# A change to a kernel

A Trainium2 kernel in Tile. Each change is traced through the code before it is run; then its result is given, and at the end why.

## The inputs

From the reference program:

~~~python
D_MODEL = 1024
BATCH = 1
SEQ = 1024
DEPTH = 1
FOX_HEADS = 8
FOX_HEAD_DIM = 64
FOX_WIDTH = FOX_HEADS * FOX_HEAD_DIM
RET_HEADS = 4
RET_HEAD_DIM = 128
RET_WIDTH = RET_HEADS * RET_HEAD_DIM
MIX_WIDTH = FOX_WIDTH + RET_WIDTH
D_FF = 4 * D_MODEL
Q_BLOCK = 128
RET_CHUNK = 128
ROPE_BASE = 10000.0
EPS = 1e-6
N_MOD = 6
IN_COLS = 4 * FOX_WIDTH + FOX_HEADS + 4 * RET_WIDTH
kernel_name = "hybrid_fox_retention_adaln_block"
_drawn_inputs = setup_inputs
def setup_inputs(seed: int = 0) -> dict:
    key = jax.random.key(seed)
    ks = jax.random.split(key, 16)
    nrm = jax.random.normal
    f32 = jnp.float32
    return {
        "x": nrm(ks[0], (BATCH, SEQ, D_MODEL), f32),
        "c": nrm(ks[1], (BATCH, D_MODEL), f32),
        "w_ada": nrm(ks[2], (DEPTH, D_MODEL, N_MOD * D_MODEL), f32) * (0.5 * D_MODEL ** -0.5),
        "b_ada": nrm(ks[3], (DEPTH, N_MOD * D_MODEL), f32) * 0.02,
        "w_in": nrm(ks[4], (DEPTH, D_MODEL, IN_COLS), f32) * D_MODEL ** -0.5,
        "b_forget": 2.0 + 0.5 * nrm(ks[5], (DEPTH, FOX_HEADS), f32),
        "q_norm_gain": 1.0 + 0.05 * nrm(ks[6], (DEPTH, FOX_HEAD_DIM), f32),
        "k_norm_gain": 1.0 + 0.05 * nrm(ks[7], (DEPTH, FOX_HEAD_DIM), f32),
        "fox_out_gain": 1.0 + 0.05 * nrm(ks[8], (DEPTH, FOX_HEADS, FOX_HEAD_DIM), f32),
        "ret_out_gain": 1.0 + 0.05 * nrm(ks[9], (DEPTH, RET_HEADS, RET_HEAD_DIM), f32),
        "w_out": nrm(ks[10], (DEPTH, MIX_WIDTH, D_MODEL), f32) * MIX_WIDTH ** -0.5,
        "w_mlp_in": nrm(ks[11], (DEPTH, D_MODEL, D_FF), f32) * D_MODEL ** -0.5,
        "w_mlp_out": nrm(ks[12], (DEPTH, D_FF, D_MODEL), f32) * D_FF ** -0.5,
    }
def setup_inputs(seed=0):
    import zlib
    import numpy as np
    out = dict(_drawn_inputs(seed))
    spreads = {}
    factors = {'b_forget': 2.821,
     'q_norm_gain': 8.0,
     'k_norm_gain': 8.0,
     'fox_out_gain': 8.0,
     'ret_out_gain': 8.0}
    for name, (base, spread) in spreads.items():
        noise = np.random.default_rng([zlib.crc32(name.encode()), seed]).standard_normal(out[name].shape)
        drawn = base * np.exp(spread * noise) if base else spread * noise
        out[name] = __import__('jax').numpy.asarray(drawn.astype(out[name].dtype))
    for name, factor in factors.items():
        out[name] = (out[name] * factor).astype(out[name].dtype)
    return out
~~~

## The kernel

This version passes the check below. Parts that the changes do not touch are left out, as marked.

~~~python
import math
from contextlib import ExitStack
import numpy as np
import concourse.bass as bass
import concourse.tile as tile
from concourse import mybir
from concourse.masks import make_identity
from concourse._compat import with_exitstack
F32 = mybir.dt.float32
F32R = mybir.dt.float32r
AF = mybir.ActivationFunctionType
ALU = mybir.AluOpType
AX = mybir.AxisListType
PSUM = bass.MemoryType.PSUM
DRAM = bass.MemoryType.DRAM
P = 128
S = 1024
D = 1024
NT = S // P
NK = D // P
FH, FD = 8, 64
RH, RD = 4, 128
FW = FH * FD
RW = RH * RD
DFF = 4 * D
EPS = 1e-6
OFF_FL = 4 * FW
OFF_R = OFF_FL + FH
CH = 512
NEG = -3.0e38
GAMMA = [1.0 - 2.0 ** (-5.0 - h) for h in range(RH)]
def _log1p_coefs(deg=10):
    k = np.arange(200)
    node = 0.5 + 0.5 * np.cos(np.pi * (k + 0.5) / 200)
    p = np.polynomial.chebyshev.Chebyshev.fit(node, np.log1p(node) / node, deg, domain=[0, 1])
    return [float(v) for v in p.convert(kind=np.polynomial.Polynomial).coef]
# ... lines 37 to 56 left out
):
    nc = tc.nc
    V, A, G, T, Q = nc.vector, nc.scalar, nc.gpsimd, nc.tensor, nc.sync
    cp = ctx.enter_context(tc.tile_pool(name="cp", bufs=1))
    wp = ctx.enter_context(tc.tile_pool(name="wp", bufs=1))
    dp = ctx.enter_context(tc.tile_pool(name="dp", bufs=1, space=DRAM))
    def tagged(tag, bufs):
        def make(shape, name, dt=F32):
            return wp.tile(shape, dt, tag=tag, name=name, bufs=bufs)
        return make
    s8 = tagged("s8", 18)
    mr = tagged("mr", 2)
# ... lines 69 to 73 left out
    def f32(ap):
        return ap.bitcast(F32)
    ident = cp.tile([P, P], F32, name="ident")
    make_identity(nc, ident)
    tri = cp.tile([P, P], F32, name="tri")
    G.memset(tri, 1.0)
    G.affine_select(out=tri, in_=tri, compare_op=ALU.is_ge, fill=0.0, base=0, pattern=[[1, P]], channel_multiplier=-1)
    sm = cp.tile([P, 210], F32, name="sm")
    used = [0]
    def cols(n):
        used[0] += n
        return sm[:, used[0] - n : used[0]]
# ... lines 86 to 94 left out
    def mod(m, k):
        return mcol[:, 8 * m + k : 8 * m + k + 1]
    rows_d = dp.tile([2, D], F32, name="rows_d")
    z_d = dp.tile([FH, S], F32, name="z_d")
    lf_d = dp.tile([FH, S], F32, name="lf_d")
    nc_d = dp.tile([FH, S], F32, name="nc_d")
    gf_d = dp.tile([S, FW], F32, name="gf_d")
    mixr_d = dp.tile([NT // 2, P, 4 * CH], F32, name="mixr_d")
    x2_d = [dp.tile([P, 2 * D], F32, name=f"x2_d{n}") for n in range(4)]
    u_d = [[dp.tile([P, 4 * CH], F32, name=f"u_d{q}{n}") for n in range(4)] for q in range(4)]
    wd_d = [[dp.tile([P, 4 * CH], F32, name=f"wd_d{q}{n}") for n in range(4)] for q in range(4)]
    def rsqrt_(ap, n):
        G.tensor_tensor(ap, ap, mhalf.to_broadcast([P, n]), op=ALU.pow)
    def split_w(raw_ap, h_ap, l_ap, eng=V):
        A.copy(h_ap, raw_ap)
        return eng.tensor_tensor(l_ap, raw_ap, f32(h_ap), op=ALU.subtract)
    px = ctx.enter_context(tc.tile_pool(name="px", bufs=1, space=PSUM))
    pT = ctx.enter_context(tc.tile_pool(name="pT", bufs=2, space=PSUM))
    pA = ctx.enter_context(tc.tile_pool(name="pA", bufs=1, space=PSUM))
    p1 = ExitStack()
    pb = p1.enter_context(tc.tile_pool(name="pb", bufs=4, space=PSUM))
    def xbank(name):
        return px.tile([P, CH], F32, tag="x", name=name)
    def bank(name):
        return pb.tile([P, CH], F32, tag="b", name=name)
    def tbank(name):
        return pT.tile([P, CH], F32, tag="T", name=name)
    def abank(name):
        return pA.tile([P, CH], F32, tag="A", name=name)
    turn = [tbank, tbank, abank]
    def rbank(name):
        turn.append(turn.pop(0))
        return turn[-1](name)
# ... lines 128 to 132 left out
    def load_ada_m(k):
        ada_m[k] = s8([P, 8, 2, P], f"wam{k}")
        for m in range(2):
            Q.dma_start(ada_m[k][:, :, m, :], wada_v[:, :, m * D + k * P : m * D + (k + 1) * P])
# ... lines 137 to 139 left out
    def load_x(g):
        xg[g] = s8([P, 2, D], f"x{g}")
        for i in range(2):
            Q.dma_start(xg[g][:, i, :], x_v[g][:, i, :])
    def load_first_w():
        wr = raw([P, 2, CH], "wr_first")
        Q.dma_start(wr, win_v[:, 0:2, OFF_R + 3 * RW : OFF_R + 4 * RW])
        early.append(wr)
# ... lines 148 to 155 left out
    V.tensor_tensor(c_act, c_act, c_sb, op=ALU.mult)
# ... lines 157 to 161 left out
    def ada_sum(w):
        for j in range(2):
            V.tensor_scalar(w[:, j], w[:, j], c_act[:, j : j + 1], None, op0=ALU.mult)
        for j in range(2, 8):
            a = w[:, j % 2]
            V.scalar_tensor_tensor(a, w[:, j], c_act[:, j : j + 1], a, op0=ALU.mult, op1=ALU.add)
    def ada_cols(w, ms, k, n):
        ps = xbank(f"mps{ms[0]}_{k}")
        for i, m in enumerate(ms):
            for j in range(n):
                T.matmul(ps[:, i : i + 1], w[:, j, i, :], ones, start=(j == 0), stop=(j == n - 1))
        for i, m in enumerate(ms):
            V.tensor_tensor(mod(m, k), ps[:, i : i + 1], bT[:, 8 * m + k : 8 * m + k + 1], op=ALU.add)
    def ada_stages(m, k, n):
        w = (mr if n > 1 else ra)([P, 8, n * P], f"wa{m}_{k}")
        def load():
            at = m * D + k * P
            tc.keep_in_program_order(A.dma_start(w, wada_v[:, :, at : at + n * P]))
        def sums():
            tc.keep_in_program_order(V.tensor_scalar(w[:, 0], w[:, 0], c_act[:, 0:1], None, op0=ALU.mult))
            for j in range(1, 8):
                V.scalar_tensor_tensor(w[:, 0], w[:, j], c_act[:, j : j + 1], w[:, 0], op0=ALU.mult, op1=ALU.add)
        def cols_():
            ps = xbank(f"mps{m}_{k}")
            for i in range(n):
                T.matmul(ps[:, i : i + 1], w[:, 0, i * P : (i + 1) * P], ones, start=True, stop=True)
            at = slice(8 * m + k, 8 * m + k + n)
            V.tensor_tensor(mcol[:, at], ps[:, 0:n], bT[:, at], op=ALU.add)
        return load, sums, cols_
    def norm_x(t):
        xt = xg[t // 2][:, t % 2, :]
        rr = r_x[:, t : t + 1]
        A.activation(ra([P, D], f"xsq{t}"), xt, AF.Square, accum_out=rr)
        V.tensor_scalar(rr, rr, 1.0 / D, EPS, op0=ALU.mult, op1=ALU.add)
        rsqrt_(rr, 1)
        V.tensor_scalar(xt, xt, rr, None, op0=ALU.mult)
    hT = {}
    def make_hT(k, half):
# ... lines 200 to 208 left out
        for dst in (h32, ht[:, 0, hs]):
            A.activation(dst, tp, AF.Identity, bias=mod(0, k), scale=mod(1, k))
        V.tensor_tensor(ht[:, 1, hs], h32, f32(ht[:, 0, hs]), op=ALU.subtract)
    def load_win(k, col, name):
        wr = raw([P, 2, CH], f"wr_{name}_{k}")
        Q.dma_start(wr, win_v[:, k : k + 2, col : col + CH])
        return wr
# ... lines 216 to 235 left out
    def proj_block(name, col, evac, hook=None):
        for half in range(2):
            proj_group(name, col, half, evac, hook)
    def copy_out(t, dst, src):
        if t % 2 == 0:
            A.copy(dst, src)
        else:
            V.tensor_copy(dst, src)
    nat = {}
    def nat_tile(name, t):
        if (name, t // 4) not in nat:
            nat[name, t // 4] = s8([P, 4, CH], f"{name}{t // 4}")
        return nat[name, t // 4][:, t % 4, :]
    fox = {}
    def fox_tile(name, n):
        if (name, n) not in fox:
            fox[name, n] = s8([P, 2, NT, P], f"{name}{n}")
        return fox[name, n]
    def fox_pair_of(name, pr):
        return fox[name, pr // 2][:, pr % 2]
# ... lines 256 to 275 left out
    def evac_rope(name):
        def go(t, ps):
# ... lines 278 to 292 left out
            G.tensor_tensor(as_, dv, cs[:, t, 64:128].unsqueeze(1).to_broadcast([P, 2 * RH, 64]), op=ALU.mult)
            V.tensor_tensor(dv[:, 0::2, :], ac[:, 0::2, :], as_[:, 1::2, :], op=ALU.subtract)
            V.tensor_tensor(dv[:, 1::2, :], as_[:, 0::2, :], ac[:, 1::2, :], op=ALU.add)
        return go
    def pinned(dst, src):
        tc.keep_in_program_order(Q.dma_start(dst, src))
    def load_gain(g):
        t = f4([P, CH], f"gain_{g.tensor.name}")
        Q.dma_start(t, g.partition_broadcast(P))
        return t
    def evac_rg(t, ps):
        d = nat_tile("gr", t)
        A.activation(d, ps, AF.Sigmoid)
        V.tensor_tensor(d, ps, d, op=ALU.mult)
        G.tensor_tensor(d, d, tabs["ret"], op=ALU.mult)
    def evac_og(t, ps):
        sg = t2([P, CH], f"sgf{t}")
        A.activation(sg, ps, AF.Sigmoid)
        G.tensor_tensor(sg, sg, tabs["fox"], op=ALU.mult)
        Q.dma_start(gf_d[t * P : (t + 1) * P, :], sg)
    def forget_logits():
# ... lines 314 to 318 left out
        V.tensor_copy(wf, wfr)
        V.tensor_tensor(wf[:, :, 32:40], wfr[:, :, 0:8], f32(wf[:, :, 0:8]), op=ALU.subtract)
        zz = s8([P, 2, S], "zz")
        z, zl = zz[:, 0, :], zz[:, 1, :]
# ... lines 323 to 331 left out
    def log_gates():
        W = S // 16
# ... lines 334 to 337 left out
        V.tensor_scalar(zz, zz, 0.0, None, op0=ALU.min)
# ... lines 339 to 344 left out
        G.tensor_tensor(p_, p_, e, op=ALU.mult)
        G.tensor_tensor(p_, zz, p_, op=ALU.subtract)
        Q.dma_start(lf_d.rearrange("h (a w) -> (h a) w", w=W), p_)
    def forget_cumsum():
        cc = s8([P, 2, S], "cc")
        Q.dma_start(cc[:FH, 0, :], lf_d)
        V.tensor_tensor_scan(
            cc[:FH, 1, :], ones[:FH, :].to_broadcast([FH, S]), cc[:FH, 0, :], 0.0, op0=ALU.mult, op1=ALU.subtract
        )
        Q.dma_start(nc_d, cc[:FH, 1, :])
    mix_ret = {}
    def retention():
        st = None
        for ch in range(NT):
# ... lines 359 to 420 left out
            A.copy(mx[:, 0, :], mp)
            V.tensor_tensor(mx[:, 1, :], mp, f32(mx[:, 0, :]), op=ALU.subtract)
            if ch % 2:
                Q.dma_start(mixr_d[ch // 2], f32(mix_ret[ch // 2].rearrange("p c m e -> p (c m e)")))
# ... lines 425 to 428 left out
    def plan(at, n, d_sum, d_col):
        m, k = cols_left[0]
        del cols_left[:n]
        stages = []
        def begin():
            stages.extend(ada_stages(m, k, n))
            stages[0]()
        todo[at].append(begin)
        todo[at + d_sum].append(lambda: stages[1]())
        todo[at + d_col].insert(0, lambda: stages[2]())
    for n in range(10):
        plan(4 * n, 2, 4, 7)
# ... lines 441 to 444 left out
    def ada_hook(k):
        for step in todo.pop(0) if todo else ():
            step()
    def ret_hook(n):
        def go(k):
            ada_hook(k)
            for _ in range(n):
                next(ret, None)
        return go
    def ahead(stage):
        def go(k):
            if k == 0:
                stage(0)
            if k + 1 < NK:
                stage(k + 1)
        return go
    def first_stage(k):
        if k + 4 < NK:
            load_ada_m(k + 4)
        if k in (4, 5):
            load_x(k - 2)
        if k == 6:
            tabs["ret"] = load_gain(ret_gain)
        ada_sum(ada_m[k])
        V.tensor_tensor(ada_m[k][:, 0], ada_m[k][:, 0], ada_m[k][:, 1], op=ALU.add)
        ada_cols(ada_m[k], [0, 1], k, 1)
        make_hT(k, 0)
# ... lines 472 to 474 left out
    for t in range(4, NT):
        norm_x(t)
    proj_group("rg", OFF_R + 3 * RW, 1, evac_rg, ahead(lambda k: make_hT(k, 1)))
    pinned(rc, rconst)
    for r in range(2):
# ... lines 480 to 491 left out
    def evac_rv(t, ps):
        copy_out(t, nat_tile("rv", t), ps)
# ... lines 494 to 501 left out
    ROWS = ((lo, hi), (hi, lo))
# ... lines 503 to 508 left out
    def prep_pair(pr):
        klt, kt, qt, wh = (s8([P, 2, S], f"{name}{pr}", dt) for name, dt in (("kl", F32R), ("kt", F32R), ("qt", F32R), ("wh", F32)))
        split = {}
        def part(name, half):
            if half:
                if name == "fk":
# ... lines 515 to 522 left out
            if name == "fk":
                A.copy(hd[:, hs], tp)
                V.tensor_tensor(rest[:, hs], tp, f32(hd[:, hs]), op=ALU.subtract)
            else:
                A.activation(hd[:, hs], tp, AF.Identity, scale=qkg)
                V.scalar_tensor_tensor(rest[:, hs], tp, qkg, f32(hd[:, hs]), op0=ALU.mult, op1=ALU.subtract)
            if half:
                return
# ... lines 531 to 539 left out
            for n in range(2):
                Q.dma_start(wh[:, n, :], nc_d[2 * pr + n, :].partition_broadcast(P))
        return (klt, kt, qt, wh), [lambda name=name, half=half: part(name, half) for name in ("fk", "fq") for half in (1, 0)]
    def first_pair(pr):
        klt, kt, qt, wh = (s8([P, 2, S], f"{name}{pr}", dt) for name, dt in (("kl", F32R), ("kt", F32R), ("qt", F32R), ("wh", F32)))
        rests = []
        for n in range(2):
            Q.dma_start(wh[:, n, :], nc_d[2 * pr + n, :].partition_broadcast(P))
        def part(name, half):
            tp = rbank(f"{name}p{pr}{half}")
            for i in range(4):
                T.transpose(tp[:, i * P : (i + 1) * P], fox_pair_of(name, pr)[:, half * 4 + i, :], ident)
            hs = slice(half * CH, (half + 1) * CH)
            if name == "fk":
                for n, (own, _) in enumerate(ROWS):
                    A.copy(kt[own, n, hs], tp[own, :])
                for n, (own, _) in enumerate(ROWS):
                    V.tensor_tensor(klt[own, n, hs], tp[own, :], f32(kt[own, n, hs]), op=ALU.subtract)
            else:
                if half:
# ... lines 560 to 562 left out
                for n, (own, _) in enumerate(ROWS):
                    V.scalar_tensor_tensor(
                        rests[0][own, hs], tp[own, :], qkg[own, :], f32(qt[own, n, hs]), op0=ALU.mult, op1=ALU.subtract
                    )
            if half:
                return
            for n, (own, oth) in enumerate(ROWS):
# ... lines 570 to 572 left out
                else:
                    Q.dma_start(f32(qt[oth, n, :]), f32(rests[0][own, :]))
        return (klt, kt, qt, wh), [lambda name=name, half=half: part(name, half) for name in ("fk", "fq") for half in (1, 0)]
    for _ in ret:
        pass
    parts = []
    def prep_hook(k):
        nonlocal ops
        ada_hook(k)
        if k == 0:
            ops, made = first_pair(0)
            parts.extend(made)
        elif k % 2 == 0:
            parts.pop(0)()
# ... lines 587 to 590 left out
    for n, m in enumerate((2, 5)):
# ... lines 592 to 595 left out
        Q.dma_start(rows_d[n, :].rearrange("(k p) -> k p", p=P), gs)
    for part in parts:
        part()
    p1.close()
    p2 = ExitStack()
    pS = p2.enter_context(tc.tile_pool(name="pS", bufs=2, space=PSUM))
    pV = p2.enter_context(tc.tile_pool(name="pV", bufs=2, space=PSUM))
    turn2 = [tbank, lambda name: pV.tile([P, CH], F32, tag="V", name=name)]
    def score_units(pr, i, ops, den, ps):
        klt, kt, qt, wh = ops
        W = (i + 1) * P
        dg = slice(i * P, W)
        mcs = [(nm2[n][:, i : i + 1], ma2[n][:, i % 4 : i % 4 + 1]) for n in range(2)]
        def unit(c0):
# ... lines 610 to 615 left out
            sp = [pS.tile([P, CH], F32, tag="S", name=f"S{pr}{n}{i}{c0}")[:, : c_.stop - c0] for n in range(2)]
# ... lines 617 to 629 left out
            def exps():
                for n in range(2):
                    A.activation(
                        ps[n][:, :W], ps[n][:, :W], AF.Exp, bias=mcs[n][0], scale=-1.0,
                        accum_out=den[:, 2 * i + n : 2 * i + n + 1],
                    )
            return exps
        return [lambda c0=c0: unit(c0) for c0 in range(0, W, CH)]
    def value_unit(pr, gg, ps, av, j2):
        js = (j2, j2 + 1)
        pts = {}
        def turned():
            for j in js:
                i0 = max(j - 2 * gg, 0)
                tp = turn2[j2 // 2 % 2](f"pt{pr}{gg}{j}").rearrange("p (n q) -> p n q", n=2)
                for n in range(2):
                    for i in range(i0, 2):
                        T.transpose(tp[:, n, i * P : (i + 1) * P], ps[i][n][:, j * P : (j + 1) * P], ident)
                pts[j] = r2([P, 2, 2 * P], f"pT{pr}{gg}{j}")
                (V.tensor_copy if j % 2 else A.copy)(pts[j][:, :, i0 * P :], tp[:, :, i0 * P :])
        def times():
            for j in js:
                i0 = max(j - 2 * gg, 0)
                at = slice(gg % 2 * 2 * P + i0 * P, (gg % 2 + 1) * 2 * P)
                for n, (own, _) in enumerate(ROWS):
                    T.matmul(
                        av[own, at],
                        fox_pair_of("fv", pr)[:, j, n * FD : (n + 1) * FD],
                        pts[j][:, n, i0 * P :],
                        start=(j == 0),
                        stop=(j == 2 * gg + 1),
                    )
        return turned, times
    def load_gate(pr):
        gt2[pr] = (raw if pr < 3 else ra)([P, NT, P], f"gt{pr}")
        Q.dma_start(gt2[pr], gf_d[:, pr * P : (pr + 1) * P].rearrange("(t p) d -> p t d", p=P))
    def finish_half(pr, g, av, den):
        gt = gt2[pr][:, 4 * g : 4 * g + 4, :]
        at = t2([P, CH], f"avT{pr}{g}")
# ... lines 669 to 673 left out
        V.scalar_tensor_tensor(dn, dn, EPS, dn, op0=ALU.mult, op1=ALU.mult)
        box = []
        def rows():
            nb = xbank(f"nb{pr}{g}")
            for i in range(4):
                T.transpose(nb[:, i * P : (i + 1) * P], at[:, i * P : (i + 1) * P], ident)
            box.append(nb)
            A.activation(o, nb, AF.Square)
            V.tensor_reduce(rr, ov, axis=AX.X, op=ALU.add)
            V.scalar_tensor_tensor(rr, rr, 1.0 / FD, dn, op0=ALU.mult, op1=ALU.add)
            rsqrt_(rr, 8)
        def norm():
            V.tensor_tensor(
                ov, box[0].rearrange("p (a d) -> p a d", d=FD), rr.unsqueeze(2).to_broadcast([P, 8, FD]), op=ALU.mult
            )
            G.tensor_tensor(o, o, gt.rearrange("p t d -> p (t d)"), op=ALU.mult)
        def turned():
            if mix_fox[pr] is None:
                mix_fox[pr] = s8([P, 2, S], f"mixf{pr}", F32R)
            mx = mix_fox[pr]
            tp = xbank(f"mtp{pr}{g}")
            for i in range(4):
                T.transpose(tp[:, i * P : (i + 1) * P], o[:, i * P : (i + 1) * P], ident)
            hs = slice(g * CH, (g + 1) * CH)
            A.copy(mx[:, 0, hs], tp)
            V.tensor_tensor(mx[:, 1, hs], tp, f32(mx[:, 0, hs]), op=ALU.subtract)
        return [rows, norm, None, turned]
    def reload_ret(g, make):
        mix_ret[g] = make([P, 2, 2, CH], f"mixr_{g}", F32R)
        Q.dma_start(f32(mix_ret[g].rearrange("p c m e -> p (c m e)")), mixr_d[g])
# ... lines 704 to 718 left out
    def first_scores(k):
        if k in (1, 2, 4, 5):
            exps = first.pop(0)()
            if exps:
                exps()
    proj_group("fv", 2 * FW, 1, evac_fox("fv"), first_scores, banks=[xbank, tbank, tbank, abank])
    LAG = 3
    x2, later = [], []
    ready, done = {(0, 3): 0}, set()
    p_of, av_of = {(0, 3): ps0}, {}
    steps = [(pr, gg) for pr in range(4) for gg in (3, 2, 1, 0)]
    ahead_s, ahead_v = steps[1:], list(steps)
    scores, values, waiting = [], [], None
    rnd = 0
# ... lines 733 to 749 left out
    def open_values(pr, gg):
        if gg % 2:
            av_of[pr, gg // 2] = abank(f"av{pr}{gg // 2}")
        return [(pr, gg, value_unit(pr, gg, p_of[pr, gg], av_of[pr, gg // 2], 2 * u), u == gg) for u in range(gg + 1)]
    nxt = exps = None
    ENG = mybir.EngineType
    load_gate(0)
    with tc.manual_schedule(engines={ENG.PE, ENG.Activation, ENG.DVE, ENG.Pool}):
        while ahead_s or scores or ahead_v or values or waiting or exps:
            if not values and ahead_v and ready.get(ahead_v[0], 1 << 30) <= rnd:
# ... lines 760 to 786 left out
            rnd += 1
    last = [p for p in later if p]
    reload_ret(2, mr)
    reload_ret(3, mr)
    p2.close()
    p3 = ExitStack()
    pb3 = p3.enter_context(tc.tile_pool(name="pb3", bufs=4, space=PSUM))
    turn3 = [lambda name: pb3.tile([P, CH], F32, tag="b3", name=name)] * 4 + [abank, xbank]
    def bank3(name):
        turn3.append(turn3.pop(0))
        return turn3[-1](name)
    gm = f4([P, D], "gm")
    Q.dma_start(gm, rows_d[0, :].partition_broadcast(P))
    wout_v = w_out.rearrange("(k p) e -> p k e", p=P)
    def x2_tok(t):
        return x2[t // 2][:, t % 2, :]
    def out_group(name, rows, nk, hf, toks, lhs, gate, hook=None):
        ps = {}
        wr = None
        cs_ = slice(hf * CH, (hf + 1) * CH)
        for kk in range(nk):
            if hook:
                hook(kk)
            if kk % 2 == 0:
                wr = raw([P, 2, CH], f"wr_{name}_{kk}")
                Q.dma_start(wr, rows(kk, cs_))
            w = wr[:, kk % 2, :]
            ws = f4([P, 2, CH], f"ws_{name}_{kk}", F32R)
            split_w(w, ws[:, 0, :], ws[:, 1, :])
            for n, t in enumerate(toks):
                if kk == 0:
                    ps[t] = bank3(f"po_{name}_{t}")
                lh, ll = lhs(kk, t)
                T.matmul(ps[t], lh, ws[:, 0, :], start=(kk == 0), stop=False)
                T.matmul(ps[t], lh, ws[:, 1, :], start=False, stop=False)
                T.matmul(ps[t], ll, ws[:, 0, :], start=False, stop=(kk == nk - 1))
        for t in toks:
            xs = x2_tok(t)[:, cs_]
            tmp = t2([P, CH], f"ga{name}{t}")
            V.tensor_tensor(tmp, ps[t], gate[:, cs_], op=ALU.mult)
            G.tensor_tensor(xs, tmp, xs, op=ALU.add)
    def mix_lhs(kk, t):
        if kk < 4:
            m = mix_ret[t // 2][:, t % 2]
            return m[:, 0, kk * P : (kk + 1) * P], m[:, 1, kk * P : (kk + 1) * P]
        m = mix_fox[kk - 4]
        return m[:, 0, t * P : (t + 1) * P], m[:, 1, t * P : (t + 1) * P]
    def wout_rows(kk, cs_):
        k = (kk + 4) % 8
        return wout_v[:, k : k + 2, cs_]
    h2r, h2 = {}, {}
    def h2_norm(t):
        xt = x2_tok(t)
        rr = r_x[:, t : t + 1]
        A.activation(ra([P, D], f"x2sq{t}"), xt, AF.Square, accum_out=rr)
        V.tensor_scalar(rr, rr, 1.0 / D, EPS, op0=ALU.mult, op1=ALU.add)
        rsqrt_(rr, 1)
        xn = [r2([P, CH], f"xn{t}{n}") for n in range(2)] if t < 5 else None
        if xn is None:
            v = s8([P, D], f"xn{t}")
            V.tensor_scalar(v, xt, rr, None, op0=ALU.mult)
            xn = [v[:, n * CH : (n + 1) * CH] for n in range(2)]
        else:
            for n in range(2):
                V.tensor_scalar(xn[n], xt[:, n * CH : (n + 1) * CH], rr, None, op0=ALU.mult)
        Q.dma_start(x2_d[t // 2][:, t % 2 * D : (t % 2 + 1) * D], xt)
        return xn
    def h2_turn(t, xn):
        half, cs_ = t // 4, slice(t % 4 * P, (t % 4 + 1) * P)
        for kq in range(2):
            tp = tbank(f"h2p{t}{kq}")
            for k in range(4):
                T.transpose(tp[:, k * P : (k + 1) * P], xn[kq][:, k * P : (k + 1) * P], ident)
            for k in range(4):
                dst, src_ = raw_of(f"r{half + 1}{kq + 1}")[:, k, cs_], tp[:, k * P : (k + 1) * P]
                sc, sh = mod(4, 4 * kq + k), mod(3, 4 * kq + k)
                if kq == 0:
                    A.activation(dst, src_, AF.Identity, bias=sh, scale=sc)
                else:
                    V.tensor_scalar(dst, src_, sc, sh, op0=ALU.mult, op1=ALU.add)
    def split_part(name, r, cs_):
        v = h2r[r][:, :, cs_]
        hh, hl = (part_of(name, part)[:, :, cs_] for part in range(2))
        A.copy(hh, v)
        V.tensor_tensor(hl, v, f32(hh), op=ALU.subtract)
    def make_h2(t):
        h2_turn(t, h2_norm(t))
        if t < 4:
            for kq in range(2):
                split_part(f"A1{kq + 1}", f"r1{kq + 1}", slice(t * P, (t + 1) * P))
        else:
            make_s2(t)
    def make_s2(t):
        cs_ = slice(t % 4 * P, (t % 4 + 1) * P)
        r21, r22, r11 = (h2r[r][:, :, cs_] for r in ("r21", "r22", "r11"))
        V.tensor_tensor(r21, r22, r21, op=ALU.add)
        V.tensor_tensor(r11, r21, r11, op=ALU.subtract)
        split_part("S2", "r11", cs_)
    def raw_of(name):
        if name not in h2r:
            h2r[name] = s8([P, 4, CH], f"h2{name}")
        return h2r[name]
    def part_of(name, part):
        if (name, part) not in h2:
            h2[name, part] = s8([P, 4, CH], f"h2{name}{part}", F32R)
        return h2[name, part]
    allt = list(range(NT))
    LO, HI = allt[:5], allt[5:]
    def finish_hook(kk):
        if last:
            last.pop(0)()
    def h2_hook(kk):
        if kk < 5:
            make_h2(kk)
    out_group("woA0", wout_rows, NK, 0, LO, mix_lhs, gm, finish_hook)
    out_group("woA1", wout_rows, NK, 1, LO, mix_lhs, gm)
    out_group("woB0", wout_rows, NK, 0, HI, mix_lhs, gm, h2_hook)
    out_group("woB1", wout_rows, NK, 1, HI, mix_lhs, gm)
    upper = [xbank, abank, tbank, tbank]
    lower = [lambda name: pb3.tile([P, CH], F32, tag="b3", name=name)] * 4
    wup_v = w_up.rearrange("(k p) e -> p k e", p=P)
    wdn_v = w_down.rearrange("(k p) e -> p k e", p=P)
    NE = 8
    W2 = 2 * P
    stores, rest22 = [], []
    def pieces(w):
        return w if isinstance(w, list) else [w]
    def minus(dst, u, v):
        if any(isinstance(w, list) for w in (dst, u, v)):
            dst, u, v = (w if isinstance(w, list) else [w[:, 0:2], w[:, 2:4]] for w in (dst, u, v))
        for a, b, c_ in zip(pieces(dst), pieces(u), pieces(v)):
            V.tensor_tensor(a, b, c_, op=ALU.subtract)
    class Eighth:
        def __init__(self, e):
            self.e = e
            self.make = (lower if e % 2 == 0 else upper)
            self.b, self.split, self.c12 = {}, {}, None
        def load(self, names):
            for name, make in (("11", raw), ("21", f4), ("12", f4), ("22", f4)):
                if name in names:
                    r, c_ = int(name[0]) - 1, int(name[1]) - 1
                    if self.e == 1 and name == "22":
                        w = self.halves(name)
                    else:
                        w = make([P, 4, W2], f"wu{self.e}_{name}")
                    self.b[name] = w
                    at = self.e * CH + c_ * W2
                    n = 4 // len(pieces(w))
                    for i, v in enumerate(pieces(w)):
                        Q.dma_start(v, wup_v[:, 4 * r + n * i : 4 * r + n * i + n, at : at + W2])
        def halves(self, name):
            return [r2([P, 2, W2], f"wu{self.e}_{name}{i}") for i in range(2)]
        def halve(self, name):
            s = self.split[name] = mr([P, 2, 4, W2], f"wu{self.e}s{name}", F32R)
            w = pieces(self.b[name])
            n = 4 // len(w)
            for i, v in enumerate(w):
                r = split_w(v, s[:, 0, n * i : n * i + n], s[:, 1, n * i : n * i + n])
            if name == "22" and self.e > 1:
                rest22[:] = [r]
        def product(self, left, name, banks, first):
            if name not in self.split:
                self.halve(name)
            s = self.split.pop(name)
            for f in range(2):
                for k in range(4):
                    for m, (pw, ph) in enumerate(((0, 0), (0, 1), (1, 0))):
                        T.matmul(
                            banks[f],
                            s[:, pw, k, f * P : (f + 1) * P],
                            h2[left, ph][:, k, :],
                            start=(first and k == 0 and m == 0),
                            stop=(k == 3 and m == 2),
                            skip_group_check=not first,
                        )
        def square(self, st, f):
            if self.e < 2 and st is not self.c12:
                A.activation(st[:, f], st[:, f], AF.Relu)
                A.activation(st[:, f], st[:, f], AF.Square)
            else:
                V.scalar_tensor_tensor(st[:, f], st[:, f], 0.0, st[:, f], op0=ALU.max, op1=ALU.mult)
        def put(self, n, st):
            at = self.e % 2 * 2 * CH
            stores.append(lambda: Q.dma_start(u_d[self.e // 2][n][:, at : at + 2 * CH], st.rearrange("p f c -> p (f c)")))
        def one(self):
            self.X = [self.make[f](f"X{self.e}_{f}") for f in range(2)]
            self.product("A11", "11", self.X, True)
            self.ua = s8([P, 2, 2, CH], f"ua{self.e}")
            self.c11, self.c22 = self.ua[:, 0], self.ua[:, 1]
            for f in range(2):
                A.copy(self.c11[:, f], self.X[f])
        def two(self):
            Y = [self.make[2 + f](f"Y{self.e}_{f}") for f in range(2)]
            self.product("A12", "21", Y, True)
            self.Y = Y
            if self.e > 1:
                self.tees()
                self.end_two()
        def end_two(self):
            for f in range(2):
                V.tensor_tensor(self.c11[:, f], self.Y[f], self.c11[:, f], op=ALU.add)
                self.square(self.c11, f)
            self.put(0, self.c11)
        def tees(self):
            b = self.b
            V.tensor_tensor(b["12"], b["12"], b["11"], op=ALU.subtract)
            b["2"] = self.halves("2") if self.e == 1 else ra([P, 4, W2], f"wt{self.e}")
            if rest22:
                with tc.issue_after(rest22[0].ins):
                    minus(b["2"], b["22"], b["12"])
            else:
                minus(b["2"], b["22"], b["12"])
        def six(self):
            self.product("S2", "2", self.X, False)
            self.ub = s8([P, 2, 2, CH], f"ub{self.e}")
            self.c12, self.c21 = self.ub[:, 0], self.ub[:, 1]
            for f in range(2):
                A.copy(self.c12[:, f], self.X[f])
            if self.e > 1:
                self.more_tees()
        def more_tees(self):
            b = self.b
            minus(b["11"], b["2"], b["11"])
            minus(b["21"], b["21"], b["2"])
        def five(self):
            self.Z = [self.make[2 + f](f"Z{self.e}_{f}") for f in range(2)]
            self.product("S1", "12", self.Z, True)
            for f in range(2):
                A.copy(self.c22[:, f], self.Z[f])
        def seven(self):
            self.product("S3", "11", self.X, False)
            for f in range(2):
                V.tensor_tensor(self.c22[:, f], self.X[f], self.c22[:, f], op=ALU.add)
                self.square(self.c22, f)
            self.put(3, self.c22)
        def three(self):
            self.product("S4", "22", self.Z, False)
            for f in range(2):
                V.tensor_tensor(self.c12[:, f], self.Z[f], self.c12[:, f], op=ALU.add)
                self.square(self.c12, f)
            self.put(1, self.c12)
        def four(self):
            self.product("A22", "21", self.X, False)
            for f in range(2):
                A.activation(self.c21[:, f], self.X[f], AF.Relu)
                V.scalar_tensor_tensor(self.c21[:, f], self.X[f], 0.0, self.c21[:, f], op0=ALU.max, op1=ALU.mult)
                V.tensor_tensor(self.c21[:, f], self.c21[:, f], self.c22[:, f], op=ALU.add)
            self.put(2, self.c21)
    gf, wg = [], []
    def gate_load(n):
        if not gf:
            for hf in range(2):
                gf.append(t2([P, CH], f"gf{hf}"))
                Q.dma_start(gf[hf], rows_d[1, hf * CH : (hf + 1) * CH].partition_broadcast(P))
            t = s8([P, 2, 2, CH], "wg")
            wg.extend([t[:, i, hf] for hf in range(2)] for i in range(2))
            wg.extend([r2([P, CH], f"wg{i}{hf}") for hf in range(2)] for i in range(2))
        for hf in range(2):
            Q.dma_start(wg[n % 4][hf], wdn_v[:, n, hf * CH : (hf + 1) * CH])
    def gate_times(n):
        w = wg[n % 4]
        for hf in range(2):
            G.tensor_tensor(w[hf], w[hf], gf[hf], op=ALU.mult)
        if n % 4 < 2:
            G.tensor_tensor(w[1], w[1], w[0], op=ALU.subtract)
    def gate_store(n):
        e, c_, f = n // 4, n // 2 % 2, n % 2
        at = (e % 2 * 2 + f) * CH
        for hf in range(2):
            Q.dma_start(wd_d[e // 2][2 * c_ + hf][:, at : at + CH], wg[n % 4][hf])
    eighths = [Eighth(e) for e in range(NE)]
    e0, e1 = eighths[:2]
    whole = slice(0, CH)
    steps = [lambda e=e, n=n: getattr(eighths[e], n)() for n in ("six", "five", "seven", "three", "four") for e in range(2)]
    for e in range(2, NE):
        steps += [lambda e=e, n=n: getattr(eighths[e], n)() for n in ("one", "two", "six", "five", "seven", "three", "four")]
    side = [[] for _ in range(len(steps) + 4)]
    for n in range(32):
        at = 12 + n
        for d, what in ((0, gate_load), (1, gate_times), (2, gate_store)):
            side[at + d].append(lambda what=what, n=n: what(n))
    for e in range(2, NE):
        at = 4 if e == 2 else 10 + 7 * (e - 3)
        side[at].append(lambda e=e: eighths[e].load(("11", "21", "12")))
        at = 7 if e == 2 else 10 + 7 * (e - 3) + 4
        side[at].append(lambda e=e: eighths[e].load(("22",)))
    e0.load(("11", "21"))
    e0.halve("11")
    e0.halve("21")
    e1.load(("11", "21"))
    xn = {t: h2_norm(t) for t in HI}
    ENG = mybir.EngineType
    for e in (e0, e1):
        e.load(("12", "22"))
    with tc.manual_schedule(engines={ENG.PE, ENG.Activation, ENG.DVE}):
        e0.one()
        h2_turn(HI[0], xn[HI[0]])
        make_s2(HI[0])
        e0.tees()
        e1.halve("11")
        e0.two()
        h2_turn(HI[1], xn[HI[1]])
        make_s2(HI[1])
        e1.halve("21")
        e1.one()
        h2_turn(HI[2], xn[HI[2]])
        make_s2(HI[2])
        e1.two()
        e0.halve("2")
        e1.tees()
        split_part("S1", "r21", whole)
        e1.halve("2")
        e0.end_two()
        e0.more_tees()
        e1.end_two()
        e1.more_tees()
        split_part("A22", "r22", whole)
        r22, r12, r11 = (h2r[r] for r in ("r22", "r12", "r11"))
        V.tensor_tensor(r22, r22, r11, op=ALU.subtract)
        split_part("S3", "r22", whole)
        V.tensor_tensor(r12, r12, r11, op=ALU.subtract)
        split_part("S4", "r12", whole)
    with tc.manual_schedule(engines={ENG.SP}):
        for n, step in enumerate(steps):
            due = list(stores)
            stores.clear()
            step()
            for what in side[n] + due:
                what()
        for what in sum(side[len(steps) :], []) + stores:
            what()
    x2b = []
    for q in range(4):
        blk = {}
        def load(name):
            d, n = {"a11": (u_d, 0), "a12": (u_d, 1), "s1": (u_d, 2), "a22": (u_d, 3),
                    "b11": (wd_d, 0), "t1": (wd_d, 1), "b21": (wd_d, 2), "b22": (wd_d, 3)}[name]
            blk[name] = s8([P, 4, CH], f"{name}_{q}")
            Q.dma_start(blk[name].rearrange("p f c -> p (f c)"), d[q][n])
        def add(banks, half, hf, end=False):
            cs_ = slice(hf * CH, (hf + 1) * CH)
            for i in range(4):
                t = 4 * half + i
                xs = x2b[t // 2][:, t % 2, cs_]
                V.tensor_tensor(xs, banks[i], xs, op=ALU.add)
                if end and q == 3:
                    Q.dma_start(out[t * P : (t + 1) * P, cs_], xs)
        def product(n, av, bv, banks, first, odd):
            sa = [s8([P, 4, CH], f"sa{q}{n}{part}", F32R) for part in range(2)]
            split_w(av, sa[0], sa[1])
            if odd:
                sb = [[f4([P, 2, CH], f"sb{q}{n}{part}{g}", F32R) for g in range(2)] for part in range(2)]
                for g in range(2):
                    split_w(bv(g), sb[0][g], sb[1][g])
            else:
                sb = [mr([P, 4, CH], f"sb{q}{n}{part}", F32R) for part in range(2)]
                for g in range(2):
                    gg_ = slice(2 * g, 2 * g + 2)
                    split_w(bv(g), sb[0][:, gg_], sb[1][:, gg_])
                sb = [[s[:, 0:2], s[:, 2:4]] for s in sb]
            for i in range(4):
                ii = slice(i * P, (i + 1) * P)
                for a in range(4):
                    for m, (pa, pb_) in enumerate(((0, 0), (0, 1), (1, 0))):
                        T.matmul(
                            banks[i],
                            sa[pa][:, a, ii],
                            sb[pb_][a // 2][:, a % 2, :],
                            start=(first and a == 0 and m == 0),
                            stop=(a == 3 and m == 2),
                            skip_group_check=not first,
                        )
        def two(name):
            return lambda g: blk[name][:, 2 * g : 2 * g + 2]
        for name in ("a11", "b11", "t1", "b22", "a12", "b21"):
            load(name)
        def load_x2(n):
            x2b.append(s8([P, 2, D], f"x2b{n}"))
            Q.dma_start(x2b[n].rearrange("p i d -> p (i d)"), x2_d[n])
        t_two = [raw([P, 2, CH], f"wdt{q}{g}") for g in range(2)]
        for g in range(2):
            G.tensor_tensor(t_two[g], two("b22")(g), two("t1")(g), op=ALU.subtract)
        X = [lower[i](f"V{q}_{i}") for i in range(4)]
        product(1, blk["a11"], two("b11"), X, True, 0)
        if q == 0:
            load_x2(0)
            load_x2(1)
        load("s1")
        add(X, 0, 0)
        V.tensor_tensor(blk["a11"], blk["s1"], blk["a11"], op=ALU.subtract)
        Y = [upper[i](f"W{q}_{i}") for i in range(4)]
        product(2, blk["a12"], two("b21"), Y, True, 1)
        add(Y, 0, 0, True)
        for g in range(2):
            G.tensor_tensor(two("b11")(g), t_two[g], two("b11")(g), op=ALU.subtract)
            G.tensor_tensor(two("b21")(g), two("b21")(g), t_two[g], op=ALU.subtract)
        load("a22")
        if q == 0:
            load_x2(2)
            load_x2(3)
        product(6, blk["a11"], lambda g: t_two[g], X, False, 0)
        add(X, 0, 1)
        V.tensor_tensor(blk["a12"], blk["a12"], blk["a11"], op=ALU.subtract)
        Y = [upper[i](f"U{q}_{i}") for i in range(4)]
        product(5, blk["s1"], two("t1"), Y, True, 1)
        add(Y, 1, 1)
        V.tensor_tensor(blk["s1"], blk["a22"], blk["a11"], op=ALU.subtract)
        product(7, blk["s1"], two("b11"), X, False, 0)
        add(X, 1, 1, True)
        product(3, blk["a12"], two("b22"), Y, False, 1)
        add(Y, 0, 1, True)
        product(4, blk["a22"], two("b21"), X, False, 0)
        add(X, 1, 0, True)
    p3.close()
_INS = [
    "x", "c", "w_ada", "b_ada", "w_in", "b_forget", "q_norm_gain", "k_norm_gain",
    "fox_out_gain", "ret_out_gain", "w_out", "w_mlp_in", "w_mlp_out",
]
def _shape_constants():
    pos = np.arange(S, dtype=np.float32)
    inv = np.power(np.float32(10000.0), -np.arange(0, RD, 2, dtype=np.float32) / np.float32(RD)).astype(np.float32)
    ang = (pos[:, None] * inv[None, :]).astype(np.float32).astype(np.float64)
    rope = np.concatenate([np.cos(ang), np.sin(ang)], axis=1).astype(np.float32)
    n = np.arange(P, dtype=np.float64)[:, None]
    gam = np.array(GAMMA)[None, :]
    rconst = np.concatenate([RD**-0.5 * gam ** -(n + 1.0), EPS * gam ** (-2.0 * (n + 1.0)), gam**P + 0 * n], axis=1).astype(np.float32)
    return rope, rconst
def kernel(**inputs):
    import concourse.bacc as _bacc
    import concourse.tile as _tile
    from concourse.bass_utils import run_bass_kernel_spmd as _run
    nc = _bacc.Bacc("TRN2", target_bir_lowering=False, num_devices=1)
    arrays, args = {}, []
    def add(name, a):
        a = np.ascontiguousarray(a)
        arrays[f"in_{name}_dram"] = a
        args.append(nc.dram_tensor(f"in_{name}_dram", a.shape, mybir.dt.from_np(a.dtype), kind="ExternalInput").ap())
    for name in _INS:
        a = np.asarray(inputs[name])[0]
        if name in ("fox_out_gain", "ret_out_gain"):
            a = a.reshape(-1)
        add(name, a)
    rope, rconst = _shape_constants()
    add("rope", rope)
    add("rconst", rconst)
    args.append(nc.dram_tensor("out_0_dram", (S, D), F32, kind="ExternalOutput").ap())
    with _tile.TileContext(nc, schedule_with_timeline_sim=True) as tc:
        tile_block(tc, *args)
    r = _run(nc, [arrays], core_ids=[0])
    return r.results[0]["out_0_dram"].reshape(1, S, D)
~~~

## The check

Each version is built for the chip and then run in the instruction-level simulator with its race detector on. The run must end, and the outputs must be finite and agree with the reference within bounds. A version can fail by a data race, a semaphore race, a deadlock, NaN or inf, wrong values, a read of memory that it has not written, or a refusal by the build. The simulator fills memory that was never written with NaN and refuses most reads of bytes that still belong to an earlier tile. Tile gives a tile its slot at its first write; tiles of one tag take their slots in the order in which the code first writes them, while other ready work may be reordered; a deadlock over slots is found when the kernel is built.

## Change 1, to the kernel above

~~~diff
--- before.py
+++ after.py
@@ -1057,7 +1057,8 @@
     eighths = [Eighth(e) for e in range(NE)]
     e0, e1 = eighths[:2]
     whole = slice(0, CH)
-    steps = [lambda e=e, n=n: getattr(eighths[e], n)() for n in ("six", "five", "seven", "three", "four") for e in range(2)]
+    steps = [lambda: None] * 2
+    steps += [lambda e=e, n=n: getattr(eighths[e], n)() for n in ("five", "seven", "three", "four") for e in range(2)]
     for e in range(2, NE):
         steps += [lambda e=e, n=n: getattr(eighths[e], n)() for n in ("one", "two", "six", "five", "seven", "three", "four")]
     side = [[] for _ in range(len(steps) + 4)]
@@ -1082,12 +1083,12 @@
         e0.one()
         h2_turn(HI[0], xn[HI[0]])
         make_s2(HI[0])
-        e0.tees()
         e1.halve("11")
         e0.two()
         h2_turn(HI[1], xn[HI[1]])
         make_s2(HI[1])
         e1.halve("21")
+        e0.tees()
         e1.one()
         h2_turn(HI[2], xn[HI[2]])
         make_s2(HI[2])
@@ -1096,16 +1097,23 @@
         e1.tees()
         split_part("S1", "r21", whole)
         e1.halve("2")
+        for name in ("A22", "S3", "S4"):
+            for part in range(2):
+                part_of(name, part)
         e0.end_two()
-        e0.more_tees()
         e1.end_two()
-        e1.more_tees()
-        split_part("A22", "r22", whole)
-        r22, r12, r11 = (h2r[r] for r in ("r22", "r12", "r11"))
-        V.tensor_tensor(r22, r22, r11, op=ALU.subtract)
-        split_part("S3", "r22", whole)
-        V.tensor_tensor(r12, r12, r11, op=ALU.subtract)
-        split_part("S4", "r12", whole)
+        e0.six()
+        e0.halve("12")
+        e1.six()
+        e1.halve("12")
+    r21, r22, r12, r11 = (h2r[r] for r in ("r21", "r22", "r12", "r11"))
+    V.tensor_tensor(r21, r22, r11, op=ALU.subtract)
+    e0.more_tees()
+    split_part("S3", "r21", whole)
+    e1.more_tees()
+    V.tensor_tensor(r12, r12, r11, op=ALU.subtract)
+    split_part("S4", "r12", whole)
+    split_part("A22", "r22", whole)
     with tc.manual_schedule(engines={ENG.SP}):
         for n, step in enumerate(steps):
             due = list(stores)
~~~

### Trace

1. The hunks, in order.
 - Hunk 1: `steps` loses its two `six` entries and gains two empty ones, so its length and the `side` indices may shift.
 - Hunk 2: `e0.tees()` moves from before `e1.halve("11")` to after `e1.halve("21")`. It touches `b["12"]`, `b["22"]`, `b["11"]` and the `ra` tile `wt0`.
 - Hunk 3a: `part_of` is called early for A22, S3 and S4 (tag `s8`).
 - Hunk 3b: `e0.six`, `e0.halve("12")`, `e1.six`, `e1.halve("12")` enter the manual block. They touch banks X0 and X1, the `mr` splits, and `ub0`, `ub1` (tag `s8`).
 - Hunk 3c: the S3, S4 and A22 work leaves the block. S3 is now formed in `r21`, and A22 is split last.

2. Step indices. The old first comprehension gave 5 × 2 = 10 entries. The new one gives 2 + 4 × 2 = 10, and the loop for e = 2..7 adds 6 × 7 = 42, so 52 in both. Trip 0 runs `lambda: None`, then `due`, which holds the two `put(0)` stores left by `end_two` of e0 and e1. Trip 2 is now `five` of e0, as before. Trip 51 is `four` of e7. Index 12 in `side` still lands two trips into e = 2. Closed by the equal lengths.

3. Values of the S matrices. Does `V.tensor_tensor(r21, r22, r11, op=ALU.subtract)` form the same S3? `make_s2` leaves r21 = A21 + A22 and r11 = r21 − A11 = S2, while r22 stays A22. The old code took r22 − r11 into r22, after the A22 split. The new one puts the same difference into r21, after `split_part("S1", "r21", whole)` has read it, and that overwrite is a WAR that Tile tracks. r22 is then unchanged when `split_part("A22", "r22", whole)` reads it. S4 = r12 − r11 as before. The numbers are right.

4. The moved `tees`. It forms `b["12"] - b["11"]`, then `b["2"] = b["22"] - b["12"]`. `b["11"]` of e0 is not altered until `more_tees`, which now comes after `e0.halve("2")`. `e0.halve("12")` reads the changed `b["12"]`, which is what the old `five` split. `more_tees` writes only "11" and "21", whose first splits were taken by `halve` earlier. The later `seven` and `four` split the updated ones, since `product` pops its entry and halves again when it is missing. So values hold here too.

5. Splits in `mr`, two slots. In code order the splits are e0 11, e0 21, e1 11, e1 21, e0 2, e1 2, then e0 12, e1 12. `e0.six` pops "2" of e0 and its matmuls finish reading it before `e0.halve("12")` needs that slot. `e1.six` comes before `e1.halve("12")` in the same way. No cycle comes from these: each slot's previous reader is earlier in the code. `five` then finds "12" in `self.split`.

6. PSUM. `e0.six` accumulates into X0 with `first=False`, following `one` on the same two banks. Nothing between writes them. X1 is `xbank`, `abank`, and Y1 takes the two `tbank` slots, after the last `h2_turn`. `six` evacuates X through `A.copy` into `c12`, and `seven` continues in X, as the old order did. No bank is shared between open groups.

7. The tag with new ordering is `s8`, made by `s8 = tagged("s8", 18)`, so 18 slots. Which `s8` tiles live after the S1 split in the manual block? The four raws r11, r12, r21, r22 make 4. A11, A12, S2 and S1, two parts each, make 8. `ua0` and `ua1` make 2. That is 14 there, before the `six` calls, once the `xn` tiles of t = 5, 6, 7 have been read by their transposes. The early `part_of` calls write nothing, and a tile takes its slot at its first write, so they hold none.

8. The old order from 14, for comparison. A22 brings 16. S3 brings 18 with r21 already free to give up its slot, so 17. The S3 split frees r22, giving 16. S4's two parts bring 18, with r11 freed by the subtraction giving one to spare. After the S4 split r11 and r12 are gone: 14 parts + 2 `ua` = 16, and `ub0`, `ub1` make exactly 18. That order depends on every raw being dead before `ub` is written.

9. The new order from 14. `six` writes `self.c12[:, f]` for e0 and e1, so `ub0` and `ub1` take slots first: 16. S3's two parts bring 18, while r21 (holding S3), r22, r11 and r12 are all live: it fits exactly. After the S3 split r21 is free: 17. The subtraction into r12 is r11's last read: 16. S4's two parts bring 18, and its split frees r12: 17. What remains is r22, 12 parts (A11, A12, S2, S1, S3, S4), two `ua`, two `ub`: 1 + 12 + 2 + 2 = 17.

10. Step 8 was loose on S4: 17 after S3, then minus r22 is 16, minus r11 is 15, plus two is 17, minus r12 is 16. The final 18 is unchanged, and step 9 does not use it.

11. `split_part("A22", "r22", whole)`. `A.copy(hh, v)` gives part 0 a slot: 18. `V.tensor_tensor(hl, v, f32(hh), op=ALU.subtract)` needs a 19th, and it reads `v`, which is r22, so r22 cannot be released before this write. Can any of the other 17 be released first?
 - The 12 finished parts are read by every `Eighth` up to e = 7, as `one`, `two`, `six`, `five`, `seven`, `three` show. Those of later eighths come after `four` of e0 and e1 in code, and in any case their own `ua2` would need an `s8` slot behind this one.
 - The new A22 part 0 is read by this subtraction and by `four`.
 - `ua0` holds `c22`, and `four` reads it: `V.tensor_tensor(self.c21[:, f], self.c21[:, f], self.c22[:, f], op=ALU.add)`. `ua1` is the same.
 - `ub0` and `ub1` hold `c21`, which `four` writes and `put(2)` stores.
 `four` starts with `self.product("A22", "21", self.X, False)`, whose m = 1 matmul reads `h2["A22", 1]`, the very tile without a slot. So the slot waits on `four`, and `four` waits on the slot.

12. Could reordering escape it? First writes within one tag follow the code, so `ub0` and `ub1` precede the six parts whatever else moves, and A22 part 1 is last of them. No printed `s8` tile before this point stays live beyond those counted, and any that did would make the shortage worse. The remaining new instructions, DVE subtractions and ACT copies on `s8` tiles in SBUF, are legal for their engines.

13. Weighing. The arithmetic of hunks 1, 2 and 3c holds, and `mr` and PSUM hold. The `s8` cycle of step 11 exists on every schedule, and slot allocation happens while building, before any simulated access. The forecast is a deadlock over slots, found when the kernel is built, at the second part of A22.

Verdict before the run: it deadlocks (chance of passing: 4 in 100).

### Result

The version deadlocked.

~~~text
DeadlockException: Deadlock detected!
Tile h2A221_6540 (needed by I-6631, InstTensorTensor from kernel.py::871) is waiting for a slot of tag 's8' of pool 'wp' (bufs=18); all of that tag's slots are held by h2A110_5922, h2A111_5923, h2A120_5926, h2A121_5927, h2A220_6539, h2S10_6530, h2S11_6531, h2S20_6109, h2S21_6110, h2S30_6541, h2S31_6542, h2S40_6543, h2S41_6544, h2r22_6102, ua0_6363, ua1_6471, ub0_6581, ub1_6611.
Tile wu2s11_6903 (needed by I-6904, InstTensorCopy from kernel.py::109) is waiting for a slot of tag 'mr' of pool 'wp' (bufs=2); all of that tag's slots are held by wu0s21_6833, wu1s21_6867.
If the tiles on a line above must be live at the same time, raise bufs= for their tag or give some of them another tag.
  line 1241, in kernel: with _tile.TileContext(nc, schedule_with_timeline_sim=True) as tc:
~~~

## Trying a fix

Step 11 found this fault: h2A221 is the second A22 part, the 18 listed holders are its part 0, h2r22 and the 16 others counted there. The mr line is downstream: wu0s21 and wu1s21 belong to the two four calls, which need h2A221, so wu2s11 waits.

~~~diff
--- before.py
+++ after.py
@@ -1106,13 +1106,14 @@
         e0.halve("12")
         e1.six()
-        e1.halve("12")
     r21, r22, r12, r11 = (h2r[r] for r in ("r21", "r22", "r12", "r11"))
+    h2r["s4"] = mr([P, 4, CH], "h2s4")
     V.tensor_tensor(r21, r22, r11, op=ALU.subtract)
+    V.tensor_tensor(h2r["s4"], r12, r11, op=ALU.subtract)
     e0.more_tees()
     split_part("S3", "r21", whole)
     e1.more_tees()
-    V.tensor_tensor(r12, r12, r11, op=ALU.subtract)
-    split_part("S4", "r12", whole)
     split_part("A22", "r22", whole)
+    split_part("S4", "s4", whole)
+    e1.halve("12")
     with tc.manual_schedule(engines={ENG.SP}):
         for n, step in enumerate(steps):
~~~

With S4 formed in mr, r11 and r12 die first: 14 s8 tiles remain. S3's parts make 16, then 15; A22's make 17, then 16; S4's make 18 without a 19th. The mr tile has the 2048 elements per partition of a split. It follows e1.six, which frees a slot, and its own split frees it for e1.halve("12"). Remaining risk is a hidden cycle in later tags or a schedule-dependent fault; the counts make passing likely. Chance of passing: 85 in 100.

The patched version passed the check.

The pass confirms that the build finds no slot cycle in this order; the patched version was not run on a chip. The patch cures the fault and keeps both `six` calls in the block. It gives up the place of `e1.halve("12")` there: that split now also waits until the S4 split or the `five` of e0 frees an `mr` slot, since `h2s4` holds the one that `e1.six` frees. By the count, moving `e1.six()`, and `e1.halve("12")` with it, behind the A22 split would also fit 18 `s8` slots; no run tested that.

## Why change 1 failed

The rule, from the tool's statement of slots, is that a tile keeps its slot through its last use, so the last raw input and both parts written from it need room together. Before the change, `six` stood in `steps`, behind the splits. `ub0` and `ub1` were therefore first written after every raw tile could be released, and that order protected these lines.

On a chip. The build stops while the instructions are being ordered, so no program exists and nothing reaches a chip.

The trace in hindsight. The forecast was right, and step 11 decided it: it named the tile left without a slot, the read that keeps `r22`, and the loop through `four`.

Step 8 is loose at "S4's two parts bring 18", though its one to spare is right: with `r22` and `r11` gone the count is 15, and the parts bring 17. Step 10 had already corrected this. Step 9's recount stands: 16, 18, 17, 16, 18, 17.

Step 5 stopped at the "12" splits; the message's `mr` line concerns the later "21" splits. It went away in the patched version, which leaves their code as it was, so it followed from the `s8` cycle. The failing run settles that no unseen `s8` tile held a slot at the stop.

To carry over. When a change moves the first write of long-lived tiles ahead of work that still needs raw inputs in the same tag, recount the live tiles at each later first write, keeping an input live through the write that reads it.
